# A change to a kernel

A Trainium2 kernel in Tile. Each change is traced through the code before it is run; then its result is given, and at the end why.

## The inputs

From the reference program:

~~~python
D_MODEL = 2048
BATCH = 1
SEQ = 256
DEPTH = 1
PLE_DIM = 256
D_FF = 5632
DIFF_HEADS = 8
DIFF_HEAD_DIM = 64
DIFF_V_DIM = 2 * DIFF_HEAD_DIM
DIFF_WIDTH = DIFF_HEADS * 2 * DIFF_HEAD_DIM
HGRN_HEADS = 8
HGRN_K = 128
HGRN_V = 128
HGRN_WIDTH = HGRN_HEADS * HGRN_K
HGRN_CHUNK = 64
Q_BLOCK = 128
REL_BUCKETS = 32
REL_MAX_DIST = 128
N_IN = 3 * DIFF_WIDTH + 4 * HGRN_WIDTH + 2 * D_MODEL
EPS = 1e-6
kernel_name = "hybrid_diffattn_hgrn2_macaron_block"
_drawn_inputs = setup_inputs
def setup_inputs(seed: int = 0) -> dict:
    key = jax.random.key(seed)
    ks = jax.random.split(key, 32)
    def nrm(k, shape, scale):
        return jax.random.normal(k, shape, jnp.float32) * scale
    def gain(k, shape):
        return 1.0 + 0.1 * jax.random.normal(k, shape, jnp.float32)
    L = DEPTH
    return {
        'x': nrm(ks[0], (BATCH, SEQ, D_MODEL), 1.0),
        'p': nrm(ks[1], (L, BATCH, SEQ, PLE_DIM), 1.0),
        'ffn1_norm': gain(ks[2], (L, D_MODEL)),
        'ffn1_w_gate': nrm(ks[3], (L, D_MODEL, D_FF), D_MODEL ** -0.5),
        'ffn1_w_up': nrm(ks[4], (L, D_MODEL, D_FF), D_MODEL ** -0.5),
        'ffn1_w_down': nrm(ks[5], (L, D_FF, D_MODEL), D_FF ** -0.5),
        'mix_norm': gain(ks[6], (L, D_MODEL)),
        'w_in': nrm(ks[7], (L, D_MODEL, N_IN), D_MODEL ** -0.5),
        'q_norm': gain(ks[8], (L, DIFF_HEAD_DIM)),
        'k_norm': gain(ks[9], (L, DIFF_HEAD_DIM)),
        'lambda_q1': nrm(ks[10], (L, DIFF_HEAD_DIM), 0.1),
        'lambda_k1': nrm(ks[11], (L, DIFF_HEAD_DIM), 0.1),
        'lambda_q2': nrm(ks[12], (L, DIFF_HEAD_DIM), 0.1),
        'lambda_k2': nrm(ks[13], (L, DIFF_HEAD_DIM), 0.1),
        'diff_subln': gain(ks[14], (L, DIFF_V_DIM)),
        'rel_bias': nrm(ks[15], (REL_BUCKETS, DIFF_HEADS), 0.5),
        'hgrn_lb_logits': nrm(ks[16], (L + 1, HGRN_WIDTH), 0.5),
        'hgrn_norm': gain(ks[17], (L, HGRN_V)),
        'w_branch_a': nrm(ks[18], (L, DIFF_WIDTH, D_MODEL), DIFF_WIDTH ** -0.5),
        'w_branch_b': nrm(ks[19], (L, HGRN_WIDTH, D_MODEL), HGRN_WIDTH ** -0.5),
        'w_out': nrm(ks[20], (L, D_MODEL, D_MODEL), D_MODEL ** -0.5),
        'ffn2_norm': gain(ks[21], (L, D_MODEL)),
        'ffn2_w_gate': nrm(ks[22], (L, D_MODEL, D_FF), D_MODEL ** -0.5),
        'ffn2_w_up': nrm(ks[23], (L, D_MODEL, D_FF), D_MODEL ** -0.5),
        'ffn2_w_down': nrm(ks[24], (L, D_FF, D_MODEL), D_FF ** -0.5),
        'ple_gate_norm': gain(ks[25], (L, D_MODEL)),
        'w_ple_gate': nrm(ks[26], (L, D_MODEL, D_MODEL), D_MODEL ** -0.5),
        'w_ple_proj': nrm(ks[27], (L, PLE_DIM, D_MODEL), PLE_DIM ** -0.5),
        'ple_post_norm': gain(ks[28], (L, D_MODEL)),
    }
def setup_inputs(seed=0):
    import zlib
    import numpy as np
    out = dict(_drawn_inputs(seed))
    spreads = {}
    factors = {'lambda_q1': 200.0,
     'hgrn_lb_logits': 3.654,
     'ple_gate_norm': 3.434,
     'lambda_q2': 60.696,
     'lambda_k2': 26.336}
    for name, (base, spread) in spreads.items():
        noise = np.random.default_rng([zlib.crc32(name.encode()), seed]).standard_normal(out[name].shape)
        drawn = base * np.exp(spread * noise) if base else spread * noise
        out[name] = __import__('jax').numpy.asarray(drawn.astype(out[name].dtype))
    for name, factor in factors.items():
        out[name] = (out[name] * factor).astype(out[name].dtype)
    return out
~~~

## The kernel

This version passes the check below. Parts that the changes do not touch are left out, as marked.

~~~python
import math
from contextlib import ExitStack
import numpy as np
import concourse.bass as bass
import concourse.tile as tile
from concourse import mybir
from concourse._compat import with_exitstack
F32 = mybir.dt.float32
F32R = mybir.dt.float32r
BF16 = mybir.dt.bfloat16
I32 = mybir.dt.int32
AF = mybir.ActivationFunctionType
ALU = mybir.AluOpType
AX = mybir.AxisListType
PSUM = bass.MemoryType.PSUM
DRAM = bass.MemoryType.DRAM
P = 128
SEQ = 256
NT = SEQ // P
D = 2048
KD = D // P
DFF = 5632
NH = 8
HD = 64
VD = 128
PLE = 256
NB = 512
HALF = NB // 2
EPS = 1e-6
BUCKETS = 32
MAX_DIST = 128
NEG = -1e30
LAMBDA_INIT = 0.8 - 0.6 * math.exp(-0.3 * 0)
TOEP = 384
LEVELS = [1, 2, 4, 8, 16, 32, 64]
G_FFN1, G_MIX, G_FFN2, G_PLE = range(4)
S_Q, S_K, S_SUB, S_HG = range(4)
AHEAD = 3
WARM = 10
BANK = {"P2": "C11", "P1": "C12", "P7": "C22", "P6": "C12", "P5": "C12", "P4": "C21", "P3": "C12"}
SEVEN = ["P2", "P1", "P7", "P6", "P5", "P4", "P3"]
KS = 4
HALVES = [(0, 12), (12, 22)]
@with_exitstack
def block_kernel(ctx: ExitStack, tc: tile.TileContext, a: dict, out: bass.AP):
    nc = tc.nc
    ctx.enter_context(tc.manual_schedule())
    base = ctx.enter_context(tc.tile_pool(name="base", bufs=1))
    wp = ctx.enter_context(tc.tile_pool(name="wp", bufs=4))
    psA = ctx.enter_context(tc.tile_pool(name="psA", bufs=4, space=PSUM))
    psT = ctx.enter_context(tc.tile_pool(name="psT", bufs=2, space=PSUM))
    psM = ctx.enter_context(tc.tile_pool(name="psM", bufs=2, space=PSUM))
    dr = ctx.enter_context(tc.tile_pool(name="dr", bufs=1, space=DRAM))
    uid = [0]
    def T(pool, shape, tag, dt=F32, **kw):
        uid[0] += 1
        return pool.tile(shape, dt, tag=tag, name=f"{tag}_{uid[0]}", **kw)
    def tcol(tt):
        return slice(tt * P, (tt + 1) * P)
    def ccol(c):
        return slice(c * NB, (c + 1) * NB)
    plan = []
    def add(w, chunks, groups):
        plan.extend((w, c, g) for c in chunks for g in range(groups))
    KG, HG = KD // 2, NH // 2
    MIX = ["q0", "k0", "v0", "q1", "k1", "v1", "i0", "i1", "a0", "f0", "o0", "f1", "o1", "g0", "g1", "a1", "a2", "a3"]
    FIRST = {"q": 0, "k": 2, "v": 4, "o": 6, "f": 8, "i": 10, "g": 12, "a": 14, "b": 18}
    late = set()
    def add_ffn(gu, down):
        for part, (c0, c1) in enumerate(HALVES):
            for c in range(c0, c1, 2):
                first = [(gu, c, g) for g in range(KS // 2, KG)]
                seven = [(gu, c, p) for p in SEVEN]
                second = [(gu, c + 1, g) for g in range(KS // 2, KG)]
                if c == 0:
                    late.update(range(len(plan), len(plan) + 2 * KG))
                    order = first[:AHEAD]
                    for p, g in zip(seven[:3], first[AHEAD:]):
                        order += [p, g]
                    order += seven[3:5] + [second[0], seven[5], second[1], seven[6]] + second[2:]
                else:
                    order = [i for two in zip(seven, first) for i in two] + seven[-1:] + second
                plan.extend(order)
            plan.extend((down, c, g) for c in range(D // NB) for g in range(c0, c1))
    add_ffn("gu1", "down1")
    for m in MIX:
        add("w_in", [FIRST[m[0]] + int(m[1])], KG)
    add("w_a", range(4), HG)
    for c in range(4):
        add("w_in", [FIRST["b"] + c], KG)
        add("w_b", [c], HG)
    add("w_out", range(4), KG)
    add_ffn("gu2", "down2")
    for c in (0, 1):
        add("w_pg", [c], KG)
        add("w_pp", [2 * c, 2 * c + 1], 1)
    add("w_pg", [2, 3], KG)
    at = [0]
    ready = {}
    before_prep = {}
    fpool = [None]
    sraw = {}
    def load_four(w, c):
        r = sraw[w, c] = {}
        for name, cc, g in (("B21", c, 1), ("B22", c + 1, 1), ("B12", c + 1, 0), ("B11", c, 0)):
            r[name] = T(fpool[0], [P, 2, NB], "four", bufs=4)
            nc.sync.dma_start(r[name], a[w][cc, g])
    def prep_seven(n):
        w, c, p = plan[n]
        r = sraw[w, c]
        def halve(src):
            sh = T(fpool[0], [P, 2, NB], "sh", F32R, bufs=2)
            sl = T(fpool[0], [P, 2, NB], "sl", F32R, bufs=2)
            split(sh, sl, src)
            ready[n] = (sh, sl)
        def minus(dst, x, y):
            nc.vector.tensor_tensor(dst, x, y, op=ALU.subtract)
        if p == "P2":
            halve(r["B21"])
            r["T3"] = T(fpool[0], [P, 2, NB], "sum")
            minus(r["T3"], r["B22"], r["B12"])
        elif p == "P1":
            halve(r["B11"])
            minus(r["B12"], r["B12"], r["B11"])
        elif p == "P7":
            halve(r["T3"])
            r["T2"] = T(fpool[0], [P, 2, NB], "sum")
            minus(r["T2"], r["B22"], r["B12"])
        elif p == "P6":
            halve(r["T2"])
        elif p == "P5":
            halve(r["B12"])
            minus(r["T2"], r["B21"], r["T2"])
        elif p == "P4":
            halve(r["T2"])
        else:
            halve(r["B22"])
    def prep(n):
        if n >= len(plan):
            return
        if n in before_prep:
            for do in before_prep[n]:
                do()
        w, c, g = plan[n]
        if g in SEVEN:
            prep_seven(n)
            return
        raw = T(wp, [P, 2, NB], "raw", bufs=5)
        wh = T(wp, [P, 2, NB], "wh", F32R)
        wl = T(wp, [P, 2, NB], "wl", F32R)
        parts = [slice(0, 1), slice(1, 2)] if n == 0 else [slice(0, 2)]
        for ks in parts:
            nc.sync.dma_start(raw[:, ks, :], a[w][c, g][:, ks, :])
        for ks in parts:
            nc.scalar.copy(wh[:, ks, :], raw[:, ks, :])
            nc.vector.tensor_tensor(wl[:, ks, :], raw[:, ks, :], wh[:, ks, :].bitcast(F32), op=ALU.subtract)
        ready[n] = (wh, wl)
    tasks = []
    owed = [False]
    def spawn(task):
        alive = next(task, "end") != "end"
        if owed[0]:
            advance()
        if alive:
            tasks.append(task)
    def advance():
        owed[0] = False
        for t in list(tasks):
            if next(t, "end") == "end":
                tasks.remove(t)
    def drain():
        while tasks:
            advance()
    WHOLE = slice(0, NB)
    def three(dst, hi, lo, wh, wl, first, last, again=False):
        nc.tensor.matmul(dst, hi, wh, start=first, stop=False, skip_group_check=again)
        nc.tensor.matmul(dst, hi, wl, start=False, stop=False, skip_group_check=again)
        nc.tensor.matmul(dst, lo, wh, start=False, stop=last, skip_group_check=again)
    def group(n, act, first, last, dsts):
        AH, AL, k0 = act[:3]
        wh, wl = ready[n]
        for k2 in range(2):
            kt = 2 * plan[n][2] + k2
            for dst, tt, cols in dsts:
                hi, lo = AH[:, kt - k0, tcol(tt)], AL[:, kt - k0, tcol(tt)]
                three(dst, hi, lo, wh[:, k2, cols], wl[:, k2, cols], first and k2 == 0, last and k2 == 1)
    def begin(item):
        n = at[0]
        assert plan[n] == item, (plan[n], item)
        if owed[0]:
            advance()
        for m in (n + AHEAD - 1, n + AHEAD):
            if m < len(plan) and (m < n + AHEAD) == (m in late and plan[m][2] in SEVEN):
                prep(m)
        at[0] += 1
        owed[0] = True
        return n
    def stream(w, c, groups, act, dsts, held=0, g0=0):
        for g in range(g0, g0 + groups - held):
            n = begin((w, c, g))
            group(n, act, g == g0, g == g0 + groups - 1, dsts)
            if g < g0 + groups - 1:
                advance()
    def pair(w, c, act, copies, done):
        banks, opened, left = {}, set(), {}
        for n in range(at[0], at[0] + len(SEVEN) + KG * 2 - KS):
            cc, g = plan[n][1:]
            for b in [BANK[g]] if g in SEVEN else ["C11", "C21"] if cc == c else ["C12", "C22"]:
                left[b] = left.get(b, 0) + 1
        def bank(b):
            if b not in banks:
                banks[b] = T(psA, [P, NB], "acc")
            left[b] -= 1
            first = b not in opened
            opened.add(b)
            return banks[b], first, left[b] == 0
        while left:
            item = plan[at[0]]
            n = begin(item)
            cc, g = item[1:]
            if g in SEVEN:
                dst, first, last = bank(BANK[g])
                ZH, ZL = act[3:]
                wh, wl = ready[n]
                z = int(g[1]) - 1
                for k2 in range(2):
                    three(dst, ZH[:, z, k2, :], ZL[:, z, k2, :], wh[:, k2, :], wl[:, k2, :],
                          first and k2 == 0, (last or g in copies) and k2 == 1, BANK[g] in ("C12", "C22"))
                if g in copies:
                    copies[g](dst)
            else:
                both = [bank(b) for b in (("C11", "C21") if cc == c else ("C12", "C22"))]
                AH, AL, k0 = act[:3]
                wh, wl = ready[n]
                for k2 in range(2):
                    kt = 2 * g + k2
                    for tt, (dst, first, last) in enumerate(both):
                        hi, lo = AH[:, kt - k0, tcol(tt)], AL[:, kt - k0, tcol(tt)]
                        three(dst, hi, lo, wh[:, k2, :], wl[:, k2, :], first and k2 == 0, last and k2 == 1, cc != c)
            for names in (("C11", "C21"), ("C12", "C22")):
                if all(left.get(b) == 0 for b in names):
                    for b in names:
                        del left[b]
                    spawn(done[names](*[banks[b] for b in names]))
                    break
            else:
                advance()
    def product(w, c, groups, act, g0=0):
        acc = [T(psA, [P, NB], "acc") for _ in range(NT)]
        stream(w, c, groups, act, [(acc[tt], tt, WHOLE) for tt in range(NT)], g0=g0)
        return acc
    def last_product(w, c, groups, act):
        dsts = [(T(psA, [P, NB], "acc"), 0, WHOLE)]
        for cols in (slice(0, HALF), slice(HALF, NB)):
            dsts.append((T(psM, [P, NB], "ms")[:, :HALF], 1, cols))
        stream(w, c, groups, act, dsts, AHEAD)
        for d in dsts:
            for i in range(AHEAD):
                group(at[0] + i, act, False, i == AHEAD - 1, [d])
            yield d
    def split(H, L, src, gain=None):
        if gain is None:
            nc.scalar.copy(H, src)
            nc.vector.tensor_tensor(L, src, H.bitcast(F32), op=ALU.subtract)
        else:
            nc.scalar.activation(H, src, AF.Copy, scale=gain)
            nc.vector.scalar_tensor_tensor(L, src, gain, H.bitcast(F32), op0=ALU.mult, op1=ALU.subtract)
    def inv_rms(ss, n, count, tag):
        m = T(base, [P, n], tag + "m", bufs=2)
        nc.vector.tensor_scalar(m, ss, 1.0 / count, EPS, op0=ALU.mult, op1=ALU.add)
        r = T(base, [P, n], tag + "r", bufs=4)
        nc.gpsimd.tensor_tensor(r, m, neghalf[:, :n], op=ALU.pow)
        return r
    def row_rms(ss4):
        ss = T(base, [P, NT], "ss", bufs=2)
        nc.vector.tensor_reduce(ss, ss4, axis=AX.X, op=ALU.add)
        return inv_rms(ss, NT, D, "row")
    def square_sum(dst, src):
        junk = T(base, [P, NB], "junk", bufs=2)
        nc.scalar.activation(junk, src, AF.Square, accum_out=dst)
    def two_k_tiles(src_of, H, L, kt, gain=None):
        tp = T(psT, [P, 2, SEQ], "tp")
        for i in range(2):
            for tt in range(NT):
                nc.tensor.transpose(tp[:, i, tcol(tt)], src_of(tt, kt + i), ident)
        if gain is None:
            split(H[:, kt : kt + 2, :], L[:, kt : kt + 2, :], tp)
        else:
            for i in range(2):
                split(H[:, kt + i, :], L[:, kt + i, :], tp[:, i, :], gain[:, kt + i : kt + i + 1])
    def transposes(src, n=4, order=None):
        tp = T(psT, [P, 4, P], "tp")
        for i in range(n):
            nc.tensor.transpose(tp[:, i, :], src[:, i * P : (i + 1) * P], ident if order is None else order)
        return tp
    def new_act(seven=False):
        Z = len(SEVEN) * 2 * P
        flat = [T(base, [P, Z + (KD - KS) * SEQ], n, F32R) for n in ("AH", "AL")]
        if not seven:
            return (*[f[:, : KD * SEQ].rearrange("p (k n) -> p k n", n=SEQ) for f in flat], 0)
        rest = [f[:, Z:].rearrange("p (k n) -> p k n", n=SEQ) for f in flat]
        return (*rest, KS, *[f[:, :Z].rearrange("p (z k n) -> p z k n", k=2, n=P) for f in flat])
    def seven_inputs(act, lo, hi, only=None):
        A = {"A11": lo[:, :, tcol(0)], "A21": lo[:, :, tcol(1)], "A12": hi[:, :, tcol(0)], "A22": hi[:, :, tcol(1)]}
        def operand(p, src):
            split(act[3][:, int(p[1]) - 1], act[4][:, int(p[1]) - 1], src)
        def combined(p, name, x, y, op):
            A[name] = T(base, [P, 2, P], "comb", bufs=2)
            nc.vector.tensor_tensor(A[name], A[x], A[y], op=op)
            operand(p, A[name])
        operand("P2", A["A12"])
        operand("P1", A["A11"])
        combined("P7", "S3", "A11", "A21", ALU.subtract)
        combined("P5", "S1", "A21", "A22", ALU.add)
        combined("P6", "S2", "S1", "A11", ALU.subtract)
        operand("P4", A["A22"])
        combined("P3", "S4", "A12", "S2", ALU.subtract)
    def scaled_pair(src, gain):
        dst = T(base, [P, 2, SEQ], "junk", bufs=2)
        for i in range(2):
            nc.scalar.activation(dst[:, i, :], src[:, i, :], AF.Copy, scale=gain[:, i : i + 1])
        return dst
    def new_ss4():
        return T(base, [P, NT, 4], "ss4", bufs=2)
    def residual(acc, c, scale, ss4, act, gain, done=None):
        for tt in range(NT):
            nc.vector.scalar_tensor_tensor(
                x[:, tt, ccol(c)], acc[tt], scale, x[:, tt, ccol(c)], op0=ALU.mult, op1=ALU.add
            )
            square_sum(ss4[:, tt, c : c + 1], x[:, tt, ccol(c)])
        yield
        if c == 0 and act[2]:
            both = []
            for k in (0, 2):
                tp = T(psT, [P, 2, SEQ], "tp")
                for i in range(2):
                    for tt in range(NT):
                        nc.tensor.transpose(tp[:, i, tcol(tt)], x[:, tt, (k + i) * P : (k + i + 1) * P], ident)
                both.append(scaled_pair(tp, gain[:, k : k + 2]))
                yield
            seven_inputs(act, *both)
            return
        for k in (0, 2):
            two_k_tiles(
                lambda tt, i: x[:, tt, (i + act[2]) * P : (i + act[2] + 1) * P],
                act[0], act[1], 4 * c + k - act[2], gain[:, act[2] :],
            )
            if k == 0:
                yield
        if done is not None:
            done(row_rms(ss4))
    def residual_part(acc, c, scale):
        for tt in range(NT):
            nc.vector.scalar_tensor_tensor(
                x[:, tt, ccol(c)], acc[tt], scale, x[:, tt, ccol(c)], op0=ALU.mult, op1=ALU.add
            )
        yield
    rs = [None]
    def set_rs(r):
        rs[0] = r
    def ffn(gu, down, act, gain_next):
        with tc.tile_pool(name=gu, bufs=1) as fp:
            fpool[0] = fp
            n0 = plan.index((gu, 0, SEVEN[0]))
            for n in range(n0, len(plan)):
                if plan[n][0] == gu and plan[n][2] == SEVEN[0]:
                    before_prep.setdefault(n - AHEAD if n > n0 else at[0] + AHEAD, []).append(
                        lambda c=plan[n][1]: load_four(gu, c)
                    )
            nact = ss4 = None
            for part, (c0, c1) in enumerate(HALVES):
                count = 2 * (HALVES[0][1] - HALVES[0][0])
                hH = T(fp, [P, count, SEQ], "hH", F32R)
                hL = T(fp, [P, count, SEQ], "hL", F32R)
                def gated(gate, up, tt, s, h):
                    nc.scalar.activation(s, gate, AF.Silu, scale=rs[0][:, tt : tt + 1])
                    nc.vector.scalar_tensor_tensor(h, up, rs[0][:, tt : tt + 1], s, op0=ALU.mult, op1=ALU.mult)
                def turn(h, k):
                    two_k_tiles(lambda tt, kt: h[tt][:, (kt - k) * P : (kt - k + 1) * P], hH, hL, k)
                def one(c):
                    keep = {}
                    def copy(name):
                        def run(acc):
                            keep[name] = T(fp, [P, NB], name, bufs=2 if name in ("p1", "p7") else 1)
                            nc.scalar.copy(keep[name], acc)
                            if name == "u2":
                                nc.vector.tensor_tensor(keep["p7"], keep["p7"], keep["u2"], op=ALU.add)
                        return run
                    def plus(name, acc):
                        nc.vector.tensor_tensor(keep[name], acc, keep[name], op=ALU.add)
                        return keep[name]
                    def left_chunk(c11, c21):
                        o = [plus("p1", c11), plus("p7", c21)]
                        yield
                        while rs[0] is None:
                            yield
                        for tt in range(NT):
                            gated(o[tt][:, :HALF], o[tt][:, HALF:], tt, o[tt][:, :HALF], o[tt][:, HALF:])
                        yield
                        turn([t[:, HALF:] for t in o], 2 * (c - c0))
                    def right_chunk(c12, c22):
                        e = T(fp, [P, NB], "e")
                        if rs[0] is None:
                            nc.scalar.copy(e, c12)
                            c12 = e
                        else:
                            gated(c12[:, :HALF], c12[:, HALF:], 0, e[:, :HALF], e[:, HALF:])
                        o = plus("u4", c22)
                        yield
                        while rs[0] is None:
                            yield
                        if c12 is e:
                            gated(e[:, :HALF], e[:, HALF:], 0, e[:, :HALF], e[:, HALF:])
                        gated(o[:, :HALF], o[:, HALF:], 1, o[:, :HALF], o[:, HALF:])
                        yield
                        yield
                        turn([e[:, HALF:], o[:, HALF:]], 2 * (c - c0) + 2)
                    pair(
                        gu, c, act, {"P1": copy("p1"), "P7": copy("p7"), "P6": copy("u2"), "P5": copy("u4")},
                        {("C11", "C21"): left_chunk, ("C12", "C22"): right_chunk},
                    )
                for c in range(c0, c1, 2):
                    one(c)
                if part:
                    nact = new_act(False)
                    ss4 = new_ss4()
                for c in range(D // NB):
                    acc = product(down, c, c1 - c0, (hH, hL, 2 * c0), c0)
                    if part:
                        spawn(residual(acc, c, 0.5, ss4, nact, gain_next, set_rs if c == 3 else None))
                    else:
                        spawn(residual_part(acc, c, 0.5))
        return nact
    gains = T(base, [P, 4, KD], "gains")
    nc.sync.dma_start(gains, a["gains"])
    neghalf = T(base, [P, 16], "neghalf")
    nc.vector.memset(neghalf, -0.5)
    warm = T(base, [P, NB], "warm", BF16)
    nc.vector.memset(warm, 0.0)
    spin = T(psM, [P, NB], "ms")
    for _ in range(WARM):
        nc.tensor.matmul(spin, warm[:, :P], warm, start=True, stop=True)
    nc.scalar.activation(T(base, [P, 1], "one"), neghalf[:, 0:1], AF.Silu)
    smalls = T(base, [P, 5], "small")
    small, gsub = smalls[:, 0:4], smalls[:, 4:5]
    ident = T(base, [P, P], "ident")
    x = T(base, [P, NT, D], "x")
    ss4 = new_ss4()
    act = new_act(True)
    def load_xT(g):
        xT = T(base, [P, 2, SEQ], "junk", bufs=2)
        nc.sync.dma_start(xT, a["xT"][:, 2 * g : 2 * g + 2, :])
        for i in range(2):
            kt = 2 * g + i
            split(act[0][:, kt - KS, :], act[1][:, kt - KS, :], xT[:, i, :], gains[:, G_FFN1, kt : kt + 1])
    def load_seven():
        both = []
        for g in range(2):
            xT = T(base, [P, 2, SEQ], "junk", bufs=2)
            nc.sync.dma_start(xT, a["xT"][:, 2 * g : 2 * g + 2, :])
            for i in range(2):
                kt = 2 * g + i
                nc.scalar.activation(xT[:, i, :], xT[:, i, :], AF.Copy, scale=gains[:, G_FFN1, kt : kt + 1])
            both.append(xT)
        seven_inputs(act, *both)
    def load_x(tt, c):
        nc.sync.dma_start(x[:, tt, ccol(c)], a["x"][tcol(tt), ccol(c)])
    first_pair = plan.index(("gu1", 2, SEVEN[0]))
    for g in range(KS // 2, KG):
        before_prep[plan.index(("gu1", 0, g))] = [lambda g=g: load_xT(g)]
    before_prep.setdefault(AHEAD, []).insert(0, load_seven)
    for g in range(KG):
        before_prep.setdefault(first_pair - KG + g, []).append(lambda g=g: load_x(*divmod(g, 4)))
    for n in range(AHEAD):
        prep(n)
    nc.scalar.dma_start(ident, a["ident"])
    nc.scalar.dma_start(small, a["small"])
    def first_sums():
        for _ in range(first_pair - KG):
            yield
        for tt in range(NT):
            for c in range(4):
                square_sum(ss4[:, tt, c : c + 1], x[:, tt, ccol(c)])
                yield
        set_rs(row_rms(ss4))
    spawn(first_sums())
    act = ffn("gu1", "down1", act, gains[:, G_MIX])
    mid = ctx.enter_context(ExitStack())
    mp = mid.enter_context(tc.tile_pool(name="mid", bufs=1))
    GA = T(mp, [P, NT, D], "GA")
    V = T(mp, [P, NT, NH * VD], "V")
    yaH = T(mp, [P, NH, SEQ], "yaH", F32R)
    yaL = T(mp, [P, NH, SEQ], "yaL", F32R)
    nc.vector.tensor_scalar(gsub, small[:, S_SUB : S_SUB + 1], 1.0 - LAMBDA_INIT, None, op0=ALU.mult)
    def mix(m):
        return product("w_in", FIRST[m[0]] + int(m[1]), KG, act)
    def rcol(tt):
        return rs[0][:, tt : tt + 1]
    def spread(r, groups, width):
        return r.rearrange("p (g o) -> p g o", o=1).to_broadcast([P, groups, width])
    def copy_scaled(acc, dst, c):
        for tt in range(NT):
            nc.scalar.activation(dst[:, tt, ccol(c)], acc[tt], AF.Copy, scale=rcol(tt))
        yield
    def gate(acc, dst, c):
        for tt in range(NT):
            nc.scalar.activation(dst[:, tt, ccol(c)], acc[tt], AF.Sigmoid, scale=rcol(tt))
        yield
    def branch_input(y, H, L, gain):
        for k in range(0, NH, 2):
            tp = T(psT, [P, 2, SEQ], "tp")
            for i in range(2):
                for tt in range(NT):
                    nc.tensor.transpose(tp[:, i, tcol(tt)], y[:, tt, (k + i) * P : (k + i + 1) * P], ident)
            split(H[:, k : k + 2, :], L[:, k : k + 2, :], tp, gain)
            yield
    with tc.tile_pool(name="att", bufs=1) as ap:
# ... lines 518 to 523 left out
        def make_bias():
# ... lines 525 to 533 left out
            yield
            pv = T(psM, [P, NB], "ms")
            nc.tensor.matmul(pv[:NH, :TOEP], relb, hot, start=True, stop=True)
            vec = T(ap, [NH, TOEP], "hot")
            nc.scalar.copy(vec, pv[:NH, :TOEP])
            toep = dr.tile([NH, TOEP], F32, tag="toep", name="toep")
# ... lines 540 to 547 left out
            nc.vector.scalar_tensor_tensor(
                neglam, lexp[:, 1:2], -LAMBDA_INIT, lexp[:, 0:1], op0=ALU.add, op1=ALU.subtract
            )
            have.add("bias")
        have = set()
        def normed(acc, dst, c, gain, key):
            rr = []
            for tt in range(NT):
# ... lines 556 to 558 left out
                nc.vector.tensor_reduce(ss, sq, axis=AX.X, op=ALU.add)
                rr.append(inv_rms(ss, 8, HD, "qk"))
            yield
            yield
# ... lines 563 to 570 left out
            for tt in range(NT):
                tp = transposes(t[tt].rearrange("p g d -> p (g d)"), order=flip if dst is qT else None)
                nc.scalar.activation(dst[:, 4 * c : 4 * c + 4, tcol(tt)], tp, AF.Copy, scale=gain)
                yield
            have.add(key)
        PARTS = ((0, slice(0, SEQ), slice(0, SEQ)), (1, slice(SEQ, 3 * P), slice(P, SEQ)))
        def head(h, ya):
# ... lines 578 to 581 left out
            for j in range(2):
                hs = slice(j * HD, (j + 1) * HD)
                sp = T(psM, [P, NB], "ms")
                nc.tensor.matmul(sp[:, 0:SEQ], qT[hs, h, P:SEQ], kT[hs, h, :], start=True, stop=True)
                nc.tensor.matmul(sp[:, SEQ : SEQ + P], qT[hs, h, 0:P], kT[hs, h, 0:P], start=True, stop=True)
                sps.append(sp)
            yield
            for j in range(2):
# ... lines 590 to 603 left out
            rl = T(ap, [P, 2], "rl", bufs=2)
            nc.vector.tensor_scalar(rl, rr[:, 1, :], neglam, None, op0=ALU.mult)
            for part, cs, _ in PARTS:
                nc.vector.tensor_scalar(e[:, 1, cs], e[:, 1, cs], rl[:, part : part + 1], None, op0=ALU.mult)
                nc.vector.scalar_tensor_tensor(
                    e[:, 0, cs], e[:, 0, cs], rr[:, 0, part : part + 1], e[:, 1, cs], op0=ALU.mult, op1=ALU.add
# ... lines 610 to 615 left out
            yield
            while f"v{h // 4}" not in have:
                yield
            op = T(psT, [P, 4, P], "tp")
# ... lines 620 to 624 left out
        def attention():
            ya = T(ap, [P, NT, NH * VD], "ya")
            for h in range(NH):
                while not {f"q{h // 4}", f"k{h // 4}", "bias"} <= have:
                    yield
                spawn(head(h, ya))
                for _ in range(4):
                    yield
# ... lines 633 to 647 left out
            yield
            yield from branch_input(ya, yaH, yaL, gsub)
        spawn(make_bias())
        for m in MIX[:9]:
            acc = mix(m)
            c = int(m[1])
            if m[0] in "qk":
                which = "qk".index(m[0])
                spawn(normed(acc, (qT, kT)[which], c, small[:, S_Q + which : S_Q + which + 1], m))
            elif m[0] == "v":
                spawn(copy_scaled(acc, dv, c))
                have.add(m)
                if c == 0:
                    spawn(attention())
            elif m[0] == "i":
                spawn(copy_scaled(acc, V, c))
            else:
                spawn(gate(acc, GA, c))
        acc_f0 = mix("f0")
        drain()
    sgp = mid.enter_context(tc.tile_pool(name="sgp", bufs=1))
    SG = T(sgp, [P, NT, NH * VD], "SG")
    with tc.tile_pool(name="hg", bufs=1) as hp:
        masks = T(hp, [P, len(LEVELS), 64], "masks", I32)
        nc.gpsimd.dma_start(masks, a["masks"])
        lb2 = T(hp, [P, 2, NH], "lb2")
# ... lines 674 to 677 left out
        def lower_bound():
            yield
            nc.vector.tensor_tensor(lmax, lb2[:, 0, :], lb2[:, 1, :], op=ALU.max)
            for r in range(2):
                nc.vector.tensor_tensor(lb2[:, r, :], lb2[:, r, :], lmax, op=ALU.subtract)
            nc.scalar.activation(lb2, lb2, AF.Exp)
            nc.vector.tensor_tensor(lmax, lb2[:, 0, :], lb2[:, 1, :], op=ALU.add)
            nc.vector.reciprocal(lmax, lmax)
            nc.vector.tensor_tensor(lb, lb2[:, 0, :], lmax, op=ALU.mult)
            nc.vector.tensor_scalar(omlb, lb, -1.0, 1.0, op0=ALU.mult, op1=ALU.add)
        def silu(acc, tt, dst):
            nc.scalar.activation(dst, acc[tt], AF.Sigmoid, scale=rcol(tt))
            nc.vector.scalar_tensor_tensor(dst, acc[tt], rcol(tt), dst, op0=ALU.mult, op1=ALU.mult)
        def forget(acc, g, f, k):
            t = [T(hp, [P, NB], "tok", bufs=2) for _ in range(NT)]
# ... lines 693 to 704 left out
        def query(acc, g, q, then):
            t = [T(hp, [P, NB], "tok", bufs=2) for _ in range(NT)]
            for tt in range(NT):
                silu(acc, tt, t[tt])
            yield
            for tt in range(NT):
                nc.scalar.copy(q[:, :, tt, :], transposes(t[tt]))
                yield
            yield from then
        def silu_og(acc, c):
            for tt in range(NT):
                silu(acc, tt, SG[:, tt, ccol(c)])
            yield
        def halves(t, m):
            return t.rearrange("p h t (b u m) -> p (h t b) u m", u=2, m=m)
        def scores(f, k, q, A, off):
            for tt in range(NT):
                dp = T(psM, [P, 4, P], "ms")
                for i in range(4):
                    nc.tensor.matmul(dp[:, i, :], k[:, i, tt, :], q[:, i, tt, :], start=True, stop=True)
# ... lines 725 to 728 left out
            S = T(hp, [P, 4, NT, P], "S")
            nc.vector.memset(S, 1.0)
            for li, m in enumerate(LEVELS):
# ... lines 732 to 735 left out
                if m == 1:
                    km = k
                else:
                    km = T(hp, [P, 4, NT, P], "km")
                    nc.vector.tensor_tensor(km, k, S, op=ALU.mult)
# ... lines 741 to 745 left out
                yield
                lp = T(psM, [P, 4, NT, 64], "ms")
                q4 = qm.rearrange("p b m -> p (b m)").rearrange("p (h t n) -> p h t n", t=NT, n=64)
                for i in range(4):
# ... lines 750 to 760 left out
            yield
            lp = T(psM, [P, 4, P], "ms")
            for i in range(4):
                nc.tensor.matmul(lp[:, i, :], km[:, i, :], qm[:, i, :], start=True, stop=True)
            nc.scalar.copy(off, lp)
        def outputs(A, off, g):
            for tt in range(NT):
                op = T(psM, [P, 4, VD], "ms")
                for i in range(4):
                    vs = slice((4 * g + i) * VD, (4 * g + i + 1) * VD)
# ... lines 771 to 787 left out
        def recurrence(g, f, k, q):
            A = T(hp, [P, 4, NT, P], "A", bufs=2)
            off = T(hp, [P, 4, P], "off", bufs=2)
            yield from scores(f, k, q, A, off)
            scored[g] = (A, off)
            busy[0] = False
        scored = {}
        busy = [False]
        def start_recurrence(g, f, k, q):
            while busy[0]:
                yield
            busy[0] = True
            yield from recurrence(g, f, k, q)
# ... lines 801 to 816 left out
        def finish():
            for g in range(2):
                while g not in scored:
                    yield
                yield from outputs(*scored[g], g)
        spawn(finish())
        def branch_a(acc, c):
            for tt in range(NT):
                nc.vector.tensor_tensor(GA[:, tt, ccol(c)], GA[:, tt, ccol(c)], acc[tt], op=ALU.mult)
            yield
# ... lines 827 to 830 left out
    with tc.tile_pool(name="mrg", bufs=1) as gp:
# ... lines 832 to 836 left out
        def gate_b(acc):
            for tt in range(NT):
                nc.scalar.activation(gb[tt], acc[tt], AF.Sigmoid, scale=rcol(tt))
            yield
        def branch_b(acc, c):
            for tt in range(NT):
                nc.vector.tensor_tensor(gb[tt], gb[tt], acc[tt], op=ALU.mult)
                nc.vector.tensor_tensor(GA[:, tt, ccol(c)], GA[:, tt, ccol(c)], gb[tt], op=ALU.add)
            yield
            for k in (0, 2):
                two_k_tiles(lambda tt, kt: GA[:, tt, kt * P : (kt + 1) * P], mH, mL, 4 * c + k)
                if k == 0:
                    yield
# ... lines 850 to 855 left out
        ss4 = new_ss4()
# ... lines 857 to 861 left out
    with tc.tile_pool(name="ple", bufs=1) as pp:
# ... lines 863 to 870 left out
        def split_p():
            yield
            split(*pact[:2], pT)
        def embed(acc, c):
            for tt in range(NT):
                square_sum(pss[:, tt, c : c + 1], acc[tt])
                nc.vector.tensor_tensor(pg[:, tt, ccol(c)], acc[tt], gpost[:, ccol(c)], op=ALU.mult)
            if c == 3:
                r = row_rms(pss)
                yield
                yield
                for tt in range(NT):
                    nc.vector.tensor_scalar(pg[:, tt, :], pg[:, tt, :], r[:, tt : tt + 1], None, op0=ALU.mult)
                pr[0] = r
            yield
        def finish_chunk(dsts, c, queue):
            o = []
            for acc, tt, cols in dsts:
                o.append(T(pp, [P, NB], "o", bufs=4)[:, : cols.stop - cols.start])
                nc.scalar.activation(o[-1], acc, AF.Sigmoid, scale=rcol(tt))
            while pr[0] is None:
                yield
            for t, (_, tt, cols) in zip(o, dsts):
                xs = slice(c * NB + cols.start, c * NB + cols.stop)
                nc.vector.tensor_tensor(t, t, pg[:, tt, xs], op=ALU.mult)
                nc.vector.tensor_tensor(t, t, x[:, tt, xs], op=ALU.add)
                queue.dma_start(out[tcol(tt), xs], t)
        def gate_chunk(c):
            acc = product("w_pg", c, KG, act)
            spawn(finish_chunk([(acc[tt], tt, WHOLE) for tt in range(NT)], c, nc.gpsimd))
# ... lines 901 to 909 left out
def _blocks(w):
    k, n = w.shape
    return np.ascontiguousarray(w.reshape(k // (2 * P), 2, P, n // NB, NB).transpose(3, 0, 2, 1, 4))
def _gate_up(gate, up):
    k, n = gate.shape
    both = np.stack([gate.reshape(k, n // HALF, HALF), up.reshape(k, n // HALF, HALF)], axis=2)
    return _blocks(both.reshape(k, 2 * n))
def _feature_major(w):
    n, m = w.shape
    return np.ascontiguousarray(w.reshape(n // P, P, m).transpose(1, 0, 2))
def _buckets(dist):
    n = np.maximum(dist, 0)
    exact = BUCKETS // 2
    nf = np.maximum(n, 1).astype(np.float32)
    large = exact + (
        np.log(nf / np.float32(exact)) / np.float32(math.log(MAX_DIST / exact)) * np.float32(BUCKETS - exact)
    ).astype(np.int32)
    return np.where(n < exact, n, np.minimum(large, BUCKETS - 1))
def _constants():
    j = np.arange(TOEP)
    dist = SEQ - 1 - j
    hot = np.zeros((BUCKETS + 1, TOEP), np.float32)
    ok = dist >= 0
    hot[_buckets(dist)[ok], j[ok]] = 1.0
    hot[BUCKETS, ~ok] = NEG
    s = np.arange(P)[:, None]
    t = np.arange(64)[None, :]
    masks = np.stack([(s // (2 * m) == t // m) & (s % (2 * m) < m) for m in LEVELS], axis=1).astype(np.int32)
    return hot, masks
def _layout(v):
# ... lines 940 to 944 left out
    small = np.stack(
        [np.tile(v["q_norm"][0], 2), np.tile(v["k_norm"][0], 2), v["diff_subln"][0], v["hgrn_norm"][0]], axis=1
# ... lines 947 to 972 left out
def build(arrays):
    import concourse.bacc as bacc
    nc = bacc.Bacc("TRN2", target_bir_lowering=False, num_devices=1, dynamic_dma_scratch_size=4096)
    aps = {
        n: nc.dram_tensor(f"in_{n}", w.shape, mybir.dt.from_np(w.dtype), kind="ExternalInput").ap()
        for n, w in arrays.items()
    }
    out = nc.dram_tensor("out_y", (SEQ, D), F32, kind="ExternalOutput").ap()
    with tile.TileContext(nc) as tc:
        block_kernel(tc, aps, out)
    return nc
def kernel(**inputs):
    from concourse.bass_utils import run_bass_kernel_spmd
    arrays = _layout(inputs)
    nc = build(arrays)
    r = run_bass_kernel_spmd(nc, [{f"in_{n}": w for n, w in arrays.items()}], core_ids=[0])
    return r.results[0]["out_y"].reshape(1, SEQ, D)
~~~

## The check

Each version is built for the chip and then run in the instruction-level simulator with its race detector on. The run must end, and the outputs must be finite and agree with the reference within bounds. A version can fail by a data race, a semaphore race, a deadlock, NaN or inf, wrong values, a read of memory that it has not written, or a refusal by the build. The simulator fills memory that was never written with NaN and refuses most reads of bytes that still belong to an earlier tile. Tile gives a tile its slot at its first write; tiles of one tag take their slots in the order in which the code first writes them, while other ready work may be reordered; a deadlock over slots is found when the kernel is built. The race detector takes semaphore waits and drains, with what follows from them, as order. Queue order serves between TensorE's matmuls and transposes, except in the row-tile case below; on another engine it does not order a compute instruction's write after an earlier compute instruction's read, whatever the distance. It also counts as data races, when nothing orders them, two engines on one PSUM bank and 32-partition quadrant, reads included; two matmuls from different row tiles of one tiling mode into one bank and quadrant; and two Pool instructions in which different Q7 cores both read or both write the same 16 partitions, the cores being counted from each operand's start partition. A wait on an engine's compute instruction covers its earlier compute instructions. Most reads of SBUF or PSUM bytes last written under another tensor's name are refused, padding included.

## Change 1, to the kernel above

~~~diff
--- before.py
+++ after.py
@@ -38,6 +38,8 @@
 AHEAD = 3
 WARM = 10
 BANK = {"P2": "C11", "P1": "C12", "P7": "C22", "P6": "C12", "P5": "C12", "P4": "C21", "P3": "C12"}
+SEVEN_LAST = ["P1", "P7", "P6", "P5", "P2", "P4", "P3"]
+APART = {**BANK, "P1": "U", "P7": "V", "P6": "U", "P5": "U"}
 SEVEN = ["P2", "P1", "P7", "P6", "P5", "P4", "P3"]
 KS = 4
 HALVES = [(0, 12), (12, 22)]
@@ -65,7 +67,6 @@
     KG, HG = KD // 2, NH // 2
     MIX = ["q0", "k0", "v0", "q1", "k1", "v1", "i0", "i1", "a0", "f0", "o0", "f1", "o1", "g0", "g1", "a1", "a2", "a3"]
     FIRST = {"q": 0, "k": 2, "v": 4, "o": 6, "f": 8, "i": 10, "g": 12, "a": 14, "b": 18}
-    late = set()
     def add_ffn(gu, down):
         for part, (c0, c1) in enumerate(HALVES):
             for c in range(c0, c1, 2):
@@ -73,11 +74,8 @@
                 seven = [(gu, c, p) for p in SEVEN]
                 second = [(gu, c + 1, g) for g in range(KS // 2, KG)]
                 if c == 0:
-                    late.update(range(len(plan), len(plan) + 2 * KG))
-                    order = first[:AHEAD]
-                    for p, g in zip(seven[:3], first[AHEAD:]):
-                        order += [p, g]
-                    order += seven[3:5] + [second[0], seven[5], second[1], seven[6]] + second[2:]
+                    seven = [(gu, c, p) for p in SEVEN_LAST]
+                    order = first + [i for two in zip(seven, second) for i in two] + seven[-1:]
                 else:
                     order = [i for two in zip(seven, first) for i in two] + seven[-1:] + second
                 plan.extend(order)
@@ -102,7 +100,8 @@
     sraw = {}
     def load_four(w, c):
         r = sraw[w, c] = {}
-        for name, cc, g in (("B21", c, 1), ("B22", c + 1, 1), ("B12", c + 1, 0), ("B11", c, 0)):
+        four = (("B11", c, 0), ("B22", c + 1, 1), ("B12", c + 1, 0), ("B21", c, 1))
+        for name, cc, g in four if c == 0 else four[::-1]:
             r[name] = T(fpool[0], [P, 2, NB], "four", bufs=4)
             nc.sync.dma_start(r[name], a[w][cc, g])
     def prep_seven(n):
@@ -115,10 +114,11 @@
             ready[n] = (sh, sl)
         def minus(dst, x, y):
             nc.vector.tensor_tensor(dst, x, y, op=ALU.subtract)
+        if p in ("P1", "P2") and "T3" not in r:
+            r["T3"] = T(fpool[0], [P, 2, NB], "sum")
+            minus(r["T3"], r["B22"], r["B12"])
         if p == "P2":
             halve(r["B21"])
-            r["T3"] = T(fpool[0], [P, 2, NB], "sum")
-            minus(r["T3"], r["B22"], r["B12"])
         elif p == "P1":
             halve(r["B11"])
             minus(r["B12"], r["B12"], r["B11"])
@@ -189,9 +189,7 @@
         assert plan[n] == item, (plan[n], item)
         if owed[0]:
             advance()
-        for m in (n + AHEAD - 1, n + AHEAD):
-            if m < len(plan) and (m < n + AHEAD) == (m in late and plan[m][2] in SEVEN):
-                prep(m)
+        prep(n + AHEAD)
         at[0] += 1
         owed[0] = True
         return n
@@ -201,31 +199,33 @@
             group(n, act, g == g0, g == g0 + groups - 1, dsts)
             if g < g0 + groups - 1:
                 advance()
-    def pair(w, c, act, copies, done):
+    def pair(w, c, act, copies, done, bank_of):
         banks, opened, left = {}, set(), {}
+        home = {"U": (psM, "ms"), "V": (psM, "ms")}
         for n in range(at[0], at[0] + len(SEVEN) + KG * 2 - KS):
             cc, g = plan[n][1:]
-            for b in [BANK[g]] if g in SEVEN else ["C11", "C21"] if cc == c else ["C12", "C22"]:
+            for b in [bank_of[g]] if g in SEVEN else ["C11", "C21"] if cc == c else ["C12", "C22"]:
                 left[b] = left.get(b, 0) + 1
         def bank(b):
             if b not in banks:
-                banks[b] = T(psA, [P, NB], "acc")
+                pool, tag = home.get(b, (psA, "acc"))
+                banks[b] = T(pool, [P, NB], tag)
             left[b] -= 1
             first = b not in opened
             opened.add(b)
             return banks[b], first, left[b] == 0
-        while left:
+        while any(b in left for b in ("C11", "C12")):
             item = plan[at[0]]
             n = begin(item)
             cc, g = item[1:]
             if g in SEVEN:
-                dst, first, last = bank(BANK[g])
+                dst, first, last = bank(bank_of[g])
                 ZH, ZL = act[3:]
                 wh, wl = ready[n]
                 z = int(g[1]) - 1
                 for k2 in range(2):
                     three(dst, ZH[:, z, k2, :], ZL[:, z, k2, :], wh[:, k2, :], wl[:, k2, :],
-                          first and k2 == 0, (last or g in copies) and k2 == 1, BANK[g] in ("C12", "C22"))
+                          first and k2 == 0, (last or g in copies) and k2 == 1, bank_of[g] in ("C12", "C22", "U"))
                 if g in copies:
                     copies[g](dst)
             else:
@@ -361,12 +361,10 @@
     def ffn(gu, down, act, gain_next):
         with tc.tile_pool(name=gu, bufs=1) as fp:
             fpool[0] = fp
-            n0 = plan.index((gu, 0, SEVEN[0]))
-            for n in range(n0, len(plan)):
-                if plan[n][0] == gu and plan[n][2] == SEVEN[0]:
-                    before_prep.setdefault(n - AHEAD if n > n0 else at[0] + AHEAD, []).append(
-                        lambda c=plan[n][1]: load_four(gu, c)
-                    )
+            for n in range(at[0], len(plan)):
+                w, c, g = plan[n]
+                if w == gu and g == (SEVEN if c else SEVEN_LAST)[0]:
+                    before_prep.setdefault(n - 3 if c else n - 1, []).append(lambda c=c: load_four(gu, c))
             nact = ss4 = None
             for part, (c0, c1) in enumerate(HALVES):
                 count = 2 * (HALVES[0][1] - HALVES[0][0])
@@ -400,7 +398,10 @@
                         turn([t[:, HALF:] for t in o], 2 * (c - c0))
                     def right_chunk(c12, c22):
                         e = T(fp, [P, NB], "e")
-                        if rs[0] is None:
+                        if c == 0:
+                            nc.vector.tensor_tensor(e, c12, keep["u4"], op=ALU.add)
+                            c12 = e
+                        elif rs[0] is None:
                             nc.scalar.copy(e, c12)
                             c12 = e
                         else:
@@ -418,6 +419,7 @@
                     pair(
                         gu, c, act, {"P1": copy("p1"), "P7": copy("p7"), "P6": copy("u2"), "P5": copy("u4")},
                         {("C11", "C21"): left_chunk, ("C12", "C22"): right_chunk},
+                        APART if c == 0 else BANK,
                     )
                 for c in range(c0, c1, 2):
                     one(c)
@@ -465,18 +467,17 @@
         seven_inputs(act, *both)
     def load_x(tt, c):
         nc.sync.dma_start(x[:, tt, ccol(c)], a["x"][tcol(tt), ccol(c)])
-    first_pair = plan.index(("gu1", 2, SEVEN[0]))
     for g in range(KS // 2, KG):
         before_prep[plan.index(("gu1", 0, g))] = [lambda g=g: load_xT(g)]
-    before_prep.setdefault(AHEAD, []).insert(0, load_seven)
+    before_prep[KG - 2] = [load_seven]
     for g in range(KG):
-        before_prep.setdefault(first_pair - KG + g, []).append(lambda g=g: load_x(*divmod(g, 4)))
+        before_prep.setdefault(KG - 1 + g, []).append(lambda g=g: load_x(*divmod(g, 4)))
     for n in range(AHEAD):
         prep(n)
     nc.scalar.dma_start(ident, a["ident"])
     nc.scalar.dma_start(small, a["small"])
     def first_sums():
-        for _ in range(first_pair - KG):
+        for _ in range(KG + 1):
             yield
         for tt in range(NT):
             for c in range(4):
~~~

### Trace

1. The diff, hunk by hunk.
- Constants: `SEVEN_LAST` and `APART` are added; `APART` sends P1, P6, P5 to "U" and P7 to "V".
- `add_ffn`: `late` is removed. For c == 0 the order becomes `first`, then sevens interleaved with `second`, then the last seven.
- `load_four`: the order of the four DMAs into tag "four" (bufs=4) changes, reversed when c != 0.
- `prep_seven`: T3 (tag "sum", bufs=1) is made at the first of P1 and P2.
- `begin`: one `prep(n + AHEAD)` only.
- `pair`: takes `bank_of`; U and V live in psM "ms"; the loop's end test changes.
- `ffn`: `load_four` is keyed at n-3 for c > 0, and n-1 for c == 0.
- `right_chunk`: for c == 0, e = c12 + u4.
- Loads of x and `load_seven` get new keys; `first_sums` waits KG+1 = 9 yields.

2. The plan of gu1, c = 0. KS = 4 and KG = 8, so `first` and `second` have g = 2..7, six each. Items 0-5 are `first`. Then come P1 6, s2 7, P7 8, s3 9, P6 10, s4 11, P5 12, s5 13, P2 14, s6 15, P4 16, s7 17, P3 18. That is 19 = 7 + 16 - 4, the range counted in `pair`. Pair c = 2 starts with P2 at 19.

3. Do keys reach their preps? `prep(m)` runs in `begin(m-3)`; 0..2 run before. `load_four(gu1, 0)` sits at key 6-1 = 5, run in `begin(2)`, after `ffn` has set `fpool`. `load_seven` sits at key 6, run in `begin(3)`, before P1 is prepared and used at item 6. `load_xT` is at keys 0..5. For gu2, key n-1 is `at[0]+5`, not yet prepared. All of these are met in time.

4. x before `first_sums`. Load g is at key 7+g, issued in `begin(4+g)`. The spawn takes yield 1; the end of item k takes yield k+2, so yield 9 is at item 7 and sum j comes at item 8+j. Every load precedes its sum in code. `set_rs` comes at item 16. The left and right chunks wait for it with `while rs[0] is None`. Closed.

5. Banks. C11, C21, C12 and C22 take the four psA "acc" slots. U and V take two "ms" slots; `spin` has no reader after its last matmul. U starts once at P1, and P6 and P5 add without `start`; `skip_group_check` is true for U. The PSUM page of the Trainium skill says that a matmul without `first_mm` adds where the bit is set, so U runs P1, P1+P6, P1+P6+P5. Left counts: C11 7, C21 7, C12 7, C22 6, U 3, V 1. C11/C21 end at item 16, C12/C22 at item 18. The loop ends then, though U and V stay in `left` at 0. Closed.

6. The values of T. P1 first: T3 = B22 - B12 is taken before `minus(r["B12"], r["B12"], r["B11"])`. P7 halves T3 and then takes the single "sum" slot for T2 = B22 - T1. P6 halves T2; P5 halves T1 and makes B21 - T2. P2 finds "T3" in `r` and makes no new tile. Closed.

7. Sums of the pair. C11 = first + P2 + p1. C21 = first + P4 + (p7 + u2), with u2 = P1+P6. C12 = second + P3 + u4, with u4 = P1+P6+P5. For C22 the code gives `o = plus("u4", c22)`. Who adds P7? In `BANK` P7 goes to C22, so that bank carried it. In `APART` it goes to V, and V is read only by `copy("p7")`, which reaches only `left_chunk`. C22 therefore becomes second + P1+P6+P5, while the algorithm needs P1+P6+P5+P7. Rows 128-255 of chunk 1 lose P7 in both FFNs. The operands of P7 are A11-A21 and B22-B12 over 256 inner elements, with variance near 256·2·2/2048 = 0.5 against about 1 for the pre-activation. This is a genuine numeric fault, if the kernel runs.

8. Tag "four". Pair 0 holds B11, B22, B12, B21 in all four slots. Last readers in code:
- B11: prep of P1, item 6.
- B12: prep of P5, item 12.
- B21: `halve(r["B21"])` at prep of P2, item 14, in `begin(11)`.
- B22: `halve(r["B22"])` at prep of P3, item 18, in `begin(15)`.

The loads of pair 2 have key 19-3 = 16, so they are written in `begin(13)`. Four new tiles need all four slots, one of them B22's, whose last reader is written two items later. Whichever slot goes first, one of the four DMAs waits for that reader.

9. Does that wait close a cycle? In code order:
- Sync: the four loads (`begin(13)`), then `nc.sync.dma_start(raw...)` of item 17 (`begin(14)`).
- Scalar: `nc.scalar.copy(wh...)` of item 17 (`begin(14)`), then the `split` copy of B22 for P3 (`begin(15)`).
- Vector: the `wl` subtract of item 17, then the `sl` subtract that reads B22.

The blocked load waits for the scalar and vector reads of B22. Those stand behind the copy and subtract of item 17, which wait for raw 17, and raw 17 stands behind the blocked load on sync. The Trainium skill's DMA page says that DMA engines do not wait on semaphores; the wait is on the issuing sequencer, so a load that waits holds back the DMAs written after it. Its page on PSUM has ScalarE and VectorE queues as strict FIFO. The cycle is closed.

10. Could reordering open it? Raw 17 is independent, and a scheduler free to pass over the blocked load could issue it first. The kernel enters `tc.manual_schedule()`, which points to written order. Under the old plan P3 of pair 0 was item 13, well before the loads at key 16. For c ≥ 2, P3 is item 12 of its 19, prepared before the next loads. Only the new order puts P3 at the end, behind the next loads. The key n-3 was not moved with it.

11. Remaining places. In `right_chunk`, VectorE reads c12 in PSUM and `keep["u4"]` in SBUF, which is one PSUM input and legal; u4 was written at item 12. e is overwritten by the next pair only 19 items later. SBUF tags do not grow.

12. Weighing. Two faults stand. The slot cycle at the loads of pair 2 is met when the kernel is built and rests on written order per engine, as `manual_schedule` suggests. The missing P7 in C22 is certain on any schedule that runs, but needs a finished run to show. The forecast is a deadlock over the "four" slots; should the scheduler step around it, wrong values would follow.

Verdict before the run: it deadlocks (chance of passing: 3 in 100).

### Result

The version deadlocked.

~~~text
DeadlockException: Deadlock detected!
Tile four_93_446 (needed by I-447, InstDMACopy from kernel.py::106) is waiting for a slot of tag 'four' of pool 'gu1' (bufs=4); all of that tag's slots are held by four_38_203, four_90_440, four_91_442, four_92_444.
If the tiles on a line above must be live at the same time, raise bufs= for their tag or give some of them another tag.
  line 988, in kernel: nc = build(arrays)
  line 982, in build: with tile.TileContext(nc) as tc:
~~~

## Trying a fix

Steps 8 and 9 found it: `four_38_203` is pair 0's B22, read by P3's prep at item 18, while `four_90_440`, `four_91_442`, `four_92_444` and the waiting `four_93_446` are pair 2's loads at key 16. Step 7's missing P7 is mended too.

~~~diff
--- before.py
+++ after.py
@@ -365,5 +365,6 @@
                 w, c, g = plan[n]
                 if w == gu and g == (SEVEN if c else SEVEN_LAST)[0]:
-                    before_prep.setdefault(n - 3 if c else n - 1, []).append(lambda c=c: load_four(gu, c))
+                    key = n - 3 if c > 2 else n if c else n - 1
+                    before_prep.setdefault(key, []).append(lambda c=c: load_four(gu, c))
             nact = ss4 = None
             for part, (c0, c1) in enumerate(HALVES):
@@ -382,4 +383,6 @@
                             keep[name] = T(fp, [P, NB], name, bufs=2 if name in ("p1", "p7") else 1)
                             nc.scalar.copy(keep[name], acc)
+                            if name == "p7":
+                                keep["v"] = acc
                             if name == "u2":
                                 nc.vector.tensor_tensor(keep["p7"], keep["p7"], keep["u2"], op=ALU.add)
@@ -408,4 +411,6 @@
                             gated(c12[:, :HALF], c12[:, HALF:], 0, e[:, :HALF], e[:, HALF:])
                         o = plus("u4", c22)
+                        if c == 0:
+                            plus("u4", keep["v"])
                         yield
                         while rs[0] is None:
~~~

Key 19 puts pair 2's loads after P3's prep and before P2's, so all four slots have their last readers written. C22 gains P7 from V, one PSUM input per add, with no new tile. V keeps its "ms" slot until item 18, where nothing else wants it. The risk is P2's `sh`, written in `begin(16)`, which waits for item 16's matmuls; these depend only on earlier work, so no cycle is expected. Chance of passing: 88 in 100.

The patched version passed the check.

The run confirms that the three hunks together pass the check; the patched version was not run on a chip. It cures the deadlock: pair 2's loads are now written after P3's prep. It gives up three items of lead for them, as they share `begin(16)` with P2's prep. P3 earlier in `SEVEN_LAST` is another place to try, but no run tried it. Neither the key nor the two hunks that restore P7 were tested alone.

## Why change 1 failed

The deciding rule comes from the code and the message: with all four slots held, a load written ahead of the last reader of the tile it replaces waits for that reader, and here the build found no way past that wait. Before the change, `late` and the old order put P3's prep in `begin(12)`, one `begin` ahead of the loads.

On a chip. The build stops while the instructions are being ordered, so no program exists and nothing reaches a chip.

The trace in hindsight. The forecast was right. Steps 8 and 9 decided it.

Step 10 is false in one sentence: "P3 of pair 0 was item 13, well before". In the old order P3 was item 14. The `late` rule held its prep back to two items ahead, in `begin(12)`, and the loads at key 16 came in `begin(13)`. The margin was a single `begin`.

The result settles step 10's doubt about reordering: the build did not step around the blocked load. The message names the holders of the slots but no instruction that closes the cycle, so the exact cycle in step 9, through the raw load of item 17, stays likely.

Step 7's second fault holds in the code, but no run showed it: the deadlock came first, and the patched version mends both at once.

To carry over. When a change reorders work items that read tiles of a tag whose slots are all in use, compare the item at which the last reader is prepared with the item at which the next set of loads is written, including the look-ahead of each. A load written first is a deadlock only where that reader in turn waits for something held back by the load.
